# A change to a kernel

A Trainium2 kernel in raw Bass. Each change is traced through the code before it is run; then its result is given, and at the end why.

## The inputs

From the reference program:

~~~python
D_MODEL = 1024
BATCH = 1
SEQ = 256
DEPTH = 2
DEC_BATCH = 1
DEC_SEQ = 64
PAST_LEN = 256
CHUNK = 64
Q_BLOCK = 128
EPS = 1e-6
NEG_INF = -1e30
H_A = 4
DK_A = 32
DV_A = 64
GLA_RANK = 16
GLA_TAU = 16.0
H_D = 4
DK_D = 64
DV_D = 128
H_R = 4
DK_R = 64
DV_R = 64
ROPE_BASE = 10000.0
D_FF = 2816
W_GLA = H_A * DV_A
W_DIFF = H_D * DV_D
W_RET = H_R * DV_R
D_MIX = W_GLA + W_DIFF + W_RET
IN_SPLITS = (GLA_RANK, H_A * DK_A, H_A * DK_A, W_GLA, W_GLA,
             2 * H_D * DK_D, 2 * H_D * DK_D, W_DIFF,
             H_R * DK_R, H_R * DK_R, W_RET, W_RET)
D_IN = 3344
kernel_name = 'hymba_gla_diff_retention_macaron_step'
_drawn_inputs = setup_inputs
def setup_inputs(seed: int = 0) -> dict:
    key = jax.random.key(seed)
    ks = jax.random.split(key, 24)
    f32 = jnp.float32
    def nrm(k, shape, scale):
        return jax.random.normal(k, shape, f32) * scale
    def gain(k, shape):
        return 1.0 + 0.05 * jax.random.normal(k, shape, f32)
    return {
        'x_prompt': nrm(ks[0], (BATCH, SEQ, D_MODEL), 1.0),
        'x_sample': nrm(ks[1], (DEC_BATCH, DEC_SEQ, D_MODEL), 1.0),
        'cache_diff_k': nrm(ks[2], (DEPTH, DEC_BATCH, PAST_LEN, H_D, 2 * DK_D), 1.0),
        'cache_diff_v': nrm(ks[3], (DEPTH, DEC_BATCH, PAST_LEN, H_D, DV_D), 1.0),
        'state_gla': nrm(ks[4], (DEPTH, DEC_BATCH, H_A, DK_A, DV_A), 1.0),
        'state_ret': nrm(ks[5], (DEPTH, DEC_BATCH, H_R, DK_R, DV_R), 1.0),
        'ffn1_norm_pre': gain(ks[6], (DEPTH, D_MODEL)),
        'ffn1_w_up': nrm(ks[7], (DEPTH, D_MODEL, 2 * D_FF), D_MODEL ** -0.5),
        'ffn1_w_down': nrm(ks[8], (DEPTH, D_FF, D_MODEL), D_FF ** -0.5),
        'ffn1_norm_post': gain(ks[9], (DEPTH, D_MODEL)),
        'mix_norm_pre': gain(ks[10], (DEPTH, D_MODEL)),
        'w_in': nrm(ks[11], (DEPTH, D_MODEL, D_IN), D_MODEL ** -0.5),
        'w_gla_a2': nrm(ks[12], (DEPTH, GLA_RANK, H_A * DK_A), GLA_RANK ** -0.5),
        'b_gla_a': nrm(ks[13], (DEPTH, H_A * DK_A), 0.1),
        'gla_norm': gain(ks[14], (DEPTH, H_A, DV_A)),
        'diff_lambda': nrm(ks[15], (DEPTH, 4, DK_D), 0.1),
        'diff_subln': gain(ks[16], (DEPTH, DV_D)),
        'ret_norm': gain(ks[17], (DEPTH, H_R, DV_R)),
        'w_out': nrm(ks[18], (DEPTH, D_MIX, D_MODEL), D_MIX ** -0.5),
        'mix_norm_post': gain(ks[19], (DEPTH, D_MODEL)),
        'ffn2_norm_pre': gain(ks[20], (DEPTH, D_MODEL)),
        'ffn2_w_up': nrm(ks[21], (DEPTH, D_MODEL, 2 * D_FF), D_MODEL ** -0.5),
        'ffn2_w_down': nrm(ks[22], (DEPTH, D_FF, D_MODEL), D_FF ** -0.5),
        'ffn2_norm_post': gain(ks[23], (DEPTH, D_MODEL)),
    }
def setup_inputs(seed=0):
    import zlib
    import numpy as np
    out = dict(_drawn_inputs(seed))
    spreads = {}
    factors = {'diff_lambda': 3.473}
    for name, (base, spread) in spreads.items():
        noise = np.random.default_rng([zlib.crc32(name.encode()), seed]).standard_normal(out[name].shape)
        drawn = base * np.exp(spread * noise) if base else spread * noise
        out[name] = jnp.asarray(drawn.astype(out[name].dtype))
    for name, factor in factors.items():
        out[name] = (out[name] * factor).astype(out[name].dtype)
    return out
~~~

## The kernel

This version passes the check below. Parts that the changes do not touch are left out, as marked.

~~~python
from contextlib import ExitStack
import numpy as np
import concourse.bass as bass
from concourse import mybir
F32 = mybir.dt.float32
F32R = mybir.dt.float32r
U8 = mybir.dt.uint8
ACT = mybir.ActivationFunctionType
ALU = mybir.AluOpType
AX = mybir.AxisListType
P = 128
DEPTH, D, D_FF, D_IN = 2, 1024, 2816, 3344
T_P, T_S, PAST = 256, 64, 256
T = T_P + T_S
KD = D // P
KF = D_FF // P
TOK = (0, 128, 192)
EPS = 1e-6
RANK, H, DK_A, DV_A, DK_D, DV_D, DK_R, DV_R = 16, 4, 32, 64, 64, 128, 64, 64
# ... lines 20 to 26 left out
N_UP, N_DOWN, N_MIX, N_OUT = 2 * KF, 3 * KD, 27, KD
U_F1, U_MIX = 0, N_UP + N_DOWN
U_OUT = U_MIX + N_MIX
U_F2 = U_OUT + N_OUT
UNITS = U_F2 + N_UP + N_DOWN
SLOTS = 6
X_IN_BANK = (4, 5, 7)
X_BANK, Y_BANK = (0, 1, 4, 5, 7, 6), (0, 1, 4, 5, 7, 2)
G_F1, G_MIX = 0, KF + KD
G_OUT = G_MIX + N_MIX
G_F2 = G_OUT + N_OUT
GROUPS = G_F2 + KF + KD
# ... lines 39 to 52 left out
ATT = [(h, b) for h in range(H) for b in range(3)]
KEYS = (1, 2, 3)
BIAS_AT = (0, 128, 384)
OPENING = 4
WARM = (512, 512, 256)
PIECES = 8
G_BANK = tuple(v if v < OPENING + 2 else (v - OPENING - 2) % 3 for v in range(N_MIX))
G_PRIOR = tuple(max([w for w in range(v) if G_BANK[w] == G_BANK[v]], default=None) for v in range(N_MIX))
def tile_steps(v, *cuts):
    at = (0,) + cuts + (KD,)
# ... lines 63 to 69 stand in the diff
       ("level", 3), ("rot", 2), ("part", 10, 4, 8), ("part", 11, 0, 1), ("weight", 6), ("level", 4), ("rot", 3), ("part", 11, 1, 6), ("tok", 10),
       ("weight", 7), ("level", 5), ("part", 11, 6, 8), ("part", 12, 0, 3), ("gla_keys",), ("tok", 11), ("level", 6),
       ("part", 12, 3, 8), ("level", 7), ("ketok",), ("part", 13, 0, 5), ("level", 8), ("ret_dec",), ("part", 13, 5, 8),
       ("gla_state",), ("ret_kt", 0), ("part", 14, 0, 2), ("gla_o", 0), ("gla_o", 1), ("ret_kt", 1), ("part", 14, 2, 5), ("ret_s", 0),
       ("part", 14, 5, 8)]
    + [("tok", 0), ("att_s", 0)] + P8[15][:1] + [("tok", 4)] + P8[15][1:]
    + [("att_s", 1), ("att_a", 0), ("ret_s", 1)] + P8[16]
    + [("ret_state",), ("att_t", 0), ("att_s", 2), ("att_a", 1)] + P8[17][:1] + [("att_o", 0), ("ret_o", 0)] + P8[17][1:]
    + [("ret_o", 1), ("att_t", 1), ("att_s", 3), ("att_a", 2)] + P8[18][:1] + [("att_o", 1), ("ret_mu", 0)] + P8[18][1:]
    + [("ret_mu", 1), ("att_t", 2), ("att_s", 4), ("att_a", 3)] + P8[19][:1] + [("att_o", 2), ("tok", 1)] + P8[19][1:]
    + [("att_t", 3), ("tok", 5), ("att_s", 5), ("att_a", 4)] + P8[20][:1] + [("att_o", 3)] + P8[20][1:]
    + [("att_t", 4), ("att_s", 6), ("att_a", 5)] + P8[21][:1] + [("att_o", 4), ("tok", 2)] + P8[21][1:]
    + [("att_t", 5), ("squares", "g"), ("att_s", 7), ("att_a", 6)] + P8[22][:1] + [("att_o", 5), ("tok", 6)] + P8[22][1:]
    + [("att_t", 6), ("att_s", 8), ("att_a", 7)] + P8[23][:1] + [("att_o", 6), ("tok", 3), ("squares", "a")] + P8[23][1:]
    + [("att_t", 7), ("att_s", 9), ("att_a", 8), ("stat", "a"), ("root", "a")] + P8[24][:1] + [("att_o", 7), ("tok", 7)] + P8[24][1:]
    + [("att_t", 8), ("att_s", 10), ("att_a", 9)] + P8[25][:1] + [("att_o", 8), ("squares", "b")] + P8[25][1:]
    + [("att_t", 9), ("att_s", 11), ("att_a", 10)] + P8[26][:1]
    + [("att_o", 9), ("spread", 2), ("spread", 3), ("att_a", 11)] + P8[26][1:]
    + [("att_t", 10), ("stat", "b"), ("root", "b"), ("lo", 2), ("lo", 3), ("att_o", 10), ("att_t", 11), ("gates", 0), ("gates", 1),
       ("out", 0), ("spread", 0), ("spread", 1), ("att_o", 11), ("lo", 0), ("lo", 1), ("squares", "c"), ("out", 1), ("spread", 4),
       ("spread", 6), ("out", 2), ("lo", 4), ("stat", "c"), ("root", "c"), ("lo", 6), ("out", 3), ("spread", 5), ("spread", 7),
# ... lines 91 to 103 stand in the diff
            pe.append("logit")
            act += ["abs", "softplus"]
            dve.append("minus")
        elif kind == "decay":
            dve.append("decay")
        elif kind == "weight":
            act.append(f"weight{n}")
# ... lines 111 to 124 left out
        elif kind in ("gla_state", "ret_state"):
# ... lines 126 to 129 left out
        elif kind in ("gla_o", "ret_s", "ret_o"):
# ... lines 131 to 225 left out
def build(nc, ins, outs, table_at):
    ctx = ExitStack()
    with ctx:
        def sb(name, shape, dt=F32):
            return ctx.enter_context(nc.sbuf_tensor(name, shape, dt))
        def sem(name):
            return ctx.enter_context(nc.semaphore(name))
# ... lines 233 to 257 left out
        base = nc.sbuf_base
# ... lines 259 to 286 left out
        scores_r = nc.alloc_sbuf_tensor_at("scores_r", [P, H, 4, P], F32, offset=z0 + 4 * PLACE[DV[2]] * T)
        assert 4 * P * H <= (NZ - PLACE[DV[2]]) * T and 2 * KD <= PLACE[DKK[3]]
        rv_tok = place("rv_tok", [P, 3, 256])
        rk_tok = place("rk_tok", [P, 3, 256])
        dk_tok = place("dk_tok", [P, 3, H, P])
        dv_tok = place("dv_tok", [P, 3, H, P])
        gv_tok = place("gv_tok", [P, 3, 256])
        gk_tok = place("gk_tok", [P, 3, P])
        scores = place("scores", [P, H, 4, P])
        probs = place("probs", [P, 2, 4 * P])
        near = probs[:, :, :].rearrange("p s c -> p (s c)")[:, 0:H * 3 * 64].rearrange("p (h c) -> p h c", h=H)
        probs_t = place("probs_t", [P, 3, P])
        kc_t = place("kc_t", [P, H, PAST])
        vc = place("vc", [P, 2, H * P])
        decay = place("decay", [P, T])
# ... lines 302 to 315 left out
        var_h = place("var_h", [P, 2, 3])
        minus_half = place("minus_half", [P, 3])
        inv_h = place("inv_h", [P, 2, 3])
# ... lines 319 to 325 stand in the diff
        x_out = const[:, table_at["cos"][0]:table_at["cos"][0] + 3 * D].rearrange("p (i c) -> p i c", i=3)
        def half(i, hf):
            return i, slice(hf * 512, hf * 512 + 512)
        def slot(l, u):
            return (l * UNITS + u) % SLOTS
        def C(name):
            a, n = table_at[name]
            return const[:, a:a + n]
# ... lines 334 to 346 left out
        raw_in = [sem(f"raw_in{s}") for s in range(SLOTS)]
        w_hi, w_lo, w_used = sem("w_hi"), sem("w_lo"), sem("w_used")
        evac = sem("evac")
# ... lines 350 to 358 left out
        inv_out = sem("inv_out")
        rs_mm = sem("rs_mm")
        up_mul, silu, prod = sem("gate_scaled"), sem("silu_done"), sem("hidden_product")
# ... lines 362 to 368 stand in the diff
        passed = sem("passed")
        x_turn, x_turned, y_turn = sem("x_turned_on_pe"), sem("x_turned_and_copied"), sem("y_turned_on_pe")
        y_rows, y_scaled, y_last = sem("y_rows"), sem("y_rows_scaled"), sem("y_last_rows")
        x_mm = sem("x_mm")
        mem_set = sem("scores_zeroed")
# ... lines 374 to 377 left out
        def mark(who, instruction, name):
            reached[who] = reached[who] % len(MILESTONES[who]) + 1
            assert place_of[who][name] == reached[who], (who, name, MILESTONES[who][reached[who] - 1])
            instruction.then_inc(mix[who], 1)
        def after(e, l, who, name):
            e.wait_ge(mix[who], l * len(MILESTONES[who]) + place_of[who][name])
        def then_pass(e):
            e.sem_inc(passed, 1)
# ... lines 386 to 390 left out
        def _(sp):
            def load(l, u, s, src, k):
                sp.wait_ge(w_used, l * UNITS + u + 1)
# ... lines 394 to 396 left out
            def up_pair(l, u0, w_up, q, i):
                for g in range(2):
                    u = 2 * q + g
                    load(l, 6 * i + (u0 + u), slot(l, u0 + u), columns(w_up, l, bass.ds(3 * P * i + (g * D_FF + q * P), P)), KD)
# ... lines 401 to 419 left out
            sp.dma_start(const[:, P:FIRST], ins["tables"][:, P:FIRST]).then_inc(first_consts, 16)
            norms = ("ffn1_norm_post", "mix_norm_pre", "mix_norm_post", "ffn2_norm_pre", "ffn2_norm_post")
            for n, name in enumerate(norms):
                r = (n + 1) * DEPTH * KD
                sp.dma_start(par_in[r:r + DEPTH * KD, :], ins[name].rearrange("l (k p) -> (l k) p", p=P)).then_inc(par_loaded, 16)
            sp.dma_start(par_in[ROW_B:ROW_B + DEPTH, :], ins["b_gla_a"]).then_inc(par_loaded, 16)
            sp.dma_start(par_in[ROW_GLA:ROW_GLA + 2 * DEPTH, :], ins["gla_norm"].rearrange("l (j h) v -> (l j) (h v)", j=2)
                         ).then_inc(par_loaded, 16)
            sp.dma_start(par_in[ROW_ATT:ROW_ATT + DEPTH, :], ins["diff_subln"]).then_inc(par_loaded, 16)
# ... lines 429 to 431 left out
            sp.dma_start(a2[0:RANK, :, :], ins["w_gla_a2"].rearrange("l r c -> r l c")).then_inc(lam_loaded, 16)
            sp.dma_start(a2[32:32 + RANK, :, :], ins["w_gla_a2"].rearrange("l r c -> r l c")).then_inc(lam_loaded, 16)
# ... lines 434 to 436 left out
            for l in range(DEPTH):
                ffn(l, U_F1, ins["ffn1_w_up"], ins["ffn1_w_down"], 1 if l == 0 else 0)
                sp.wait_ge(w_used, l * UNITS + U_MIX + 1)
                sp.dma_start(low_rank(raw[slot(l, U_MIX)], 0), columns(ins["w_in"], l, slice(0, RANK))
                             ).then_inc(raw_in[slot(l, U_MIX)], 16)
                for v in range(1, N_MIX):
# ... lines 443 to 445 left out
                    if n in (0, 2):
                        sp.wait_ge(evac, l * GROUPS + G_MIX + RQ + n + 3)
# ... lines 448 to 468 left out
        def hi(act, l, u, i=0):
            if u >= UNITS:
                l, u = l + 1, u - UNITS
            if l < DEPTH:
                s, cols = slot(l, u), blocks_of(u) * P
                act.wait_ge(raw_in[s], 16 * i + landed(l, u))
                if u == U_MIX:
                    act.activation(low_rank(w_h[s], 0), low_rank(raw[s], 0), ACT.Copy).then_inc(w_hi, 1)
                else:
                    act.activation(w_h[s][:, 0:cols], raw[s][:, 0:cols], ACT.Copy).then_inc(w_hi, 1)
        def lo(dve, l, u, i=0):
            if u >= UNITS:
                l, u = l + 1, u - UNITS
            if l < DEPTH:
                s, cols = slot(l, u), blocks_of(u) * P
                dve.wait_ge(w_hi, 6 * i + (l * UNITS + u + 1))
# ... lines 485 to 489 left out
        def _(pool):
# ... lines 491 to 508 left out
            def dist(l, n):
# ... lines 510 to 512 left out
                v = decay[:, cols].rearrange("p (b c) -> p b c", c=2 * c)
                mark("pool", pool.tensor_tensor(wgt[n % 2][:, cols].rearrange("p (b c) -> p b c", c=2 * c), v,
                                                v[:, :, c - 1:c].broadcast_to([P, v.shape[1], 2 * c]), ALU.subtract), f"dist{n}")
            def qk(l, n):
                cols = slice(0, T_P if LEVELS[n] >= 64 else T)
                after(pool, l, "act", f"weight{n}")
# ... lines 519 to 527 left out
            for l in range(DEPTH):
# ... lines 529 to 532 left out
                if l == 0:
                    for i in range(PIECES):
                        pool.wait_ge(w_used, SLOTS + 8 + 5 * i)
                        a, b = FIRST + i * (NCONST - FIRST) // PIECES, FIRST + (i + 1) * (NCONST - FIRST) // PIECES
                        pool.dma_start(const[:, a:b], ins["tables"][:, a:b]).then_inc(tables_loaded, 16)
                    pool.wait_ge(zeroed, 2)
                    for g in range(0, P, 32):
                        rows = slice(g, g + HEAD_ROWS)
# ... lines 541 to 552 stand in the diff
                pool.memset(s0_r[:, :, :], 0.0).then_inc(zeroed, 1)
                pool.wait_ge(zeroed, 3 + l)
                for h in range(H):
                    pool.dma_start(s0_a[32 * h:32 * h + 32, h // 2, 64 * (h % 2):64 * (h % 2) + 64], ins["state_gla"][l, 0, h]
                                   ).then_inc(states_in, 16)
                for hh in range(2):
                    pool.dma_start(s0_r[64 * hh:64 * hh + 64, :, 64 * hh:64 * hh + 64],
                                   ins["state_ret"][l, 0].rearrange("(j h) d v -> h d j v", j=2)[hh]).then_inc(states_in, 16)
                pool.memset(qz[:, :, :], 0.0)
                pool.memset(minus_half[:, :], -0.5)
# ... lines 563 to 577 stand in the diff
                    elif kind == "gla_state":
                        after(pool, l, "dve", "gla_state")
                        then_pass(pool)
                        for i, name in enumerate(("prompt", "sample")):
                            pool.dma_start(outs[f"state_gla_{name}"][bass.ds(l, 1), 0].rearrange("a h d v -> (a h d) v"),
                                           st_a[:, i, :]).then_inc(st_stored, 16)
                    elif kind == "tok" and n == 7:
                        after(pool, l, "act", "tok7")
                        then_pass(pool)
                        for t, name in ((dk_tok, "k"), (dv_tok, "v")):
                            o = outs[f"new_{name}_prompt"]
                            pool.dma_start(o[bass.ds(l, 1), 0].rearrange("a (i p) h d -> p (a i) (h d)", p=P),
                                           t[:, 0:2, :, :].rearrange("p i h d -> p i (h d)")).then_inc(kv_stored, 16)
                            o = outs[f"new_{name}_sample"]
                            pool.dma_start(o[bass.ds(l, 1), 0].rearrange("a p h d -> p (a h d)"),
# ... lines 593 to 597 left out
                    elif kind == "ret_state":
                        after(pool, l, "dve", "ret_state")
                        then_pass(pool)
                        for i, name in enumerate(("prompt", "sample")):
                            pool.dma_start(outs[f"state_ret_{name}"][bass.ds(l, 1), 0].rearrange("a (j h) d v -> (a h d) j v", j=2),
# ... lines 603 to 614 left out
        def _(pe):
            pe.sem_inc(w_used, SLOTS)
# ... lines 617 to 621 left out
            def tile_part(s, bank, k0, k1, order=range(KD), xh=xn_h, xl=xn_l):
# ... lines 623 to 625 left out
                if k1 == KD:
                    mm.then_inc(w_used, 1)
            def opening_step(l, u0, n, i, order=range(KD), xh=xn_h, xl=xn_l):
# ... lines 629 to 631 left out
                pe.wait_ge(w_hi, l * UNITS + u0 + OPENING)
# ... lines 633 to 635 left out
                pe.wait_ge(w_lo, l * UNITS + u0 + OPENING)
# ... lines 637 to 640 left out
                for t in range(OPENING):
                    mm = pe.matmul(out(t), block(w_h, t), xl[:, k, :], start=False, stop=i == KD - 1)
                    if i == KD - 1:
                        mm.then_inc(w_used, 1)
# ... lines 645 to 656 left out
            def low_rank_and_next(l, n):
# ... lines 658 to 665 left out
                for t in range(2):
# ... lines 667 to 670 left out
                    mm.then_inc(w_used, 1)
            def stat_x(l, m):
                pe.wait_ge(x_sum, l * 3 + m + 1)
                pe.matmul(ps_stat[:, 0:T], C("ones").broadcast_to([P, P]), ssum[:, :], start=True, stop=True).then_inc(x_stat, 1)
# ... lines 675 to 691 left out
            def keep_busy(n):
                for _ in range(n):
                    pe.matmul(ps_stat[:, 128:384], C("ident"), const[:, 0:256], start=True, stop=True, skip_group_check=True)
            def ffn(l, u0, g0, norm, n, m):
                def up_pair(i, q, free):
                    pe.wait_ge(w_lo, 6 * i + (l * UNITS + u0 + 2 * q + 2))
                    if free:
                        pe.wait_ge(evac, 3 * i + (l * GROUPS + g0 + q - 2))
                    for g in range(2):
                        tile_part(slot(l, u0 + 2 * q + g), 2 * q + g, 0, KD)
                if l == 0 and norm == 0:
# ... lines 703 to 710 left out
                def down_pair(i):
                    for b in range(2):
                        pe.wait_ge(evac, 2 * i + (l * GROUPS + g0 + KF + b - 1))
                        for t, (a, z_) in enumerate(THIRD):
                            u = u0 + N_UP + 3 * b + t
                            pe.wait_ge(w_lo, 6 * i + (l * UNITS + u + 1))
                            pe.wait_ge(hid_lo, (l * 2 + norm // 4) * KF + z_)
                            for k in range(a, z_):
                                mm = product(ps[:, 2 + b, 0:T], slot(l, u), k - a, hid_h[:, k, :], hid_l[:, k, :], k == 0, k == KF - 1)
                            mm.then_inc(w_used, 1)
                with pe.Fori(0, KD // 2 - 1) as i:
                    down_pair(i)
                last = l == DEPTH - 1 and norm == 4
                if last:
                    pe.wait_ge(evac, l * GROUPS + g0 + KF)
                    turned(x, X_BANK, 0, KD, x_turn)
                down_pair(KD // 2 - 1)
                stat_y(l, norm // 2)
                if last:
                    pe.wait_ge(evac, l * GROUPS + g0 + KF + KD - 1)
                    pe.wait_ge(x_turned, 6)
                    turned(y, Y_BANK, 0, KD - 1, y_turn)
                    pe.wait_ge(evac, l * GROUPS + g0 + KF + KD)
# ... lines 734 to 740 stand in the diff
                        mm = pe.transpose(ps[:, banks[2 * i + k // 4], (k % 4) * P:(k % 4) * P + P], t[:, k, TOK[i]:TOK[i] + P],
                                          C("ident"))
                    if k % 4 == 3:
                        mm.then_inc(done, 1)
            def turn_x(k):
# ... lines 746 to 749 left out
                for i in (2, 0, 1):
                    mm = pe.transpose(ps[:, X_IN_BANK[k % 3], TOK[i]:TOK[i] + P], x_in[:, i, k * P:(k + 1) * P], C("ident"))
# ... lines 752 to 755 left out
            def first_step(k):
# ... lines 757 to 759 left out
                for t in range(OPENING):
                    pe.matmul(ps[:, t, 0:T], w_h[s][:, first_block(t, k)], xn_h[:, k, :], start=k == 0, stop=False)
                pe.wait_ge(w_lo if k % 2 else first_lo, s + 1)
                for t in range(OPENING):
                    pe.matmul(ps[:, t, 0:T], w_l[s][:, first_block(t, k)], xn_h[:, k, :], start=False, stop=False)
                pe.wait_ge(xn_lo, k + 1)
                for t in range(OPENING):
                    mm = pe.matmul(ps[:, t, 0:T], w_h[s][:, first_block(t, k)], xn_l[:, k, :], start=False, stop=k == KD - 1)
                if k % 2:
                    mm.then_inc(w_used, 1)
            def first_opening():
# ... lines 771 to 777 left out
                pe.transpose(ps_m[:, 2, 0:2 * KD], par_in[0:2 * KD, :], C("ident")[0:2 * KD, 0:2 * KD]).then_inc(par_mm, 1)
# ... lines 779 to 788 left out
                for t in range(OPENING, OPENING + 2):
# ... lines 790 to 798 left out
                    part(w_l[t], xn_h, 0, KD, last=True).then_inc(w_used, 1)
                    if t == OPENING:
                        pe.wait_ge(first_consts, 16)
                        pe.wait_ge(par_loaded, N_PAR)
                        pe.transpose(ps_m[:, 3, 0:ROWS], par_in[0:ROWS, :], C("ident")[0:ROWS, 0:ROWS]).then_inc(par_mm, 1)
# ... lines 804 to 816 left out
            def shared_free(l, kind, n=""):
                i = SHARED.index((kind, n))
                if i:
                    who, name = READER[SHARED[i - 1][0]]
                    after(pe, l, who, f"{name}{SHARED[i - 1][1]}")
                else:
# ... lines 823 to 835 stand in the diff
                    mark("pe", pe.matmul(ps[:, 7, 0:T], a2[:, l, :], alr[:, :], start=True, stop=True), "logit")
                elif kind == "tok":
                    pe.wait_ge(evac, l * GROUPS + G_MIX + SPLITS[n] + 2)
                    shared_free(l, kind, n)
                    for i in range(3):
                        mm = pe.transpose(bank3[:, i * P:(i + 1) * P], z[:, PLACE[SPLITS[n]], TOK[i]:TOK[i] + P], C("ident"))
                    mark("pe", mm, f"tok{n}")
                elif kind == "level":
                    if n < 8:
# ... lines 845 to 852 stand in the diff
                        todo = [(0, 3, 0)]
                    elif n == 1:
                        todo = [(1, 0, 0), (0, 2, 0)]
                    for tile, at, b in todo:
                        for h in range(H):
                            r = slice(h * 32, h * 32 + 32)
                            if n == 0:
                                out, k, q = ps_m[:, h, 3 * P:4 * P], slice(0, P), slice(P, 2 * P)
                            else:
                                s0 = TOK[tile] + 64 * b
                                t0 = s0 + 64 if n == 1 else s0
                                out, k, q = ps_m[64 * b:64 * b + 64, h, 64 * at:64 * at + 64], slice(s0, s0 + 64), slice(t0, t0 + 64)
                            mm = pe.matmul(out, ks[r, k], qs[r, q], start=True, stop=True, skip_group_check=True)
                    mark("pe", mm, f"level{n}")
                elif kind == "ketok":
                    after(pe, l, "dve", "k_end")
                    shared_free(l, kind)
                    for i in range(3):
                        mm = pe.transpose(bank3[:, i * P:(i + 1) * P], qk_w[0][:, 1, TOK[i]:TOK[i] + P], C("ident"))
# ... lines 872 to 879 left out
                elif kind == "gla_o":
                    after(pe, l, "act", "placed")
                    pe.wait_ge(states_in, (l + 1) * 96)
                    mark("pe", heads_out(5 + n, n, scores, gv_tok, s0_a, q_s[:, :]), f"gla_o{n}")
# ... lines 884 to 916 left out
                elif kind == "ret_mu":
                    after(pe, l, "dve", f"ret_o{n}")
                    shared_free(l, kind, n)
                    mark("pe", pe.matmul(bank3[:, 0:T], C("mean64"), y[:, 6 + n, :], start=True, stop=True), f"ret_mu{n}")
                elif kind == "att_s":
                    h, b = ATT[n]
                    keys = KEYS[b] * P
                    pe.wait_ge(evac, l * GROUPS + G_MIX + DKK[h] + 2)
# ... lines 925 to 929 left out
                    else:
                        both = qz[:, h % 2, T_P:T + T_S]
                        pe.matmul(ps[:, 4, 0:PAST], both, kc_t[:, h, :], start=True, stop=True, skip_group_check=True)
                        mm = pe.matmul(ps[:, 4, PAST:keys], both, k[:, TOK[2]:T], start=True, stop=True, skip_group_check=True)
                    mark("pe", mm, f"att_s{n}")
                elif kind == "att_t":
                    after(pe, l, "dve", f"att_a{n}")
                    after(pe, l, *(("act", f"att_t{n - 1}") if n else ("dve", "gla_o1")))
                    for kt in range(KEYS[ATT[n][1]]):
                        p = probs[:, n % 2, kt * P:(kt + 1) * P]
                        mm = pe.transpose(ps[:, 6, kt * P:(kt + 1) * P], p, C("ident"))
                    mark("pe", mm, f"att_t{n}")
                elif kind == "att_o":
                    h, b = ATT[n]
# ... lines 944 to 949 stand in the diff
                        mm = pe.matmul(ps[:, 7, b * P:(b + 1) * P], v, probs_t[:, kt, :], start=b == 0, stop=kt == b, skip_group_check=True)
                    mark("pe", mm, f"att_o{n}")
                elif kind == "stat":
# ... lines 953 to 959 left out
                    if n == "a":
                        for pair in SQUARE_PAIRS:
                            for q in pair:
                                half, j = ROW_AT[q][0], list(ROW_AT).index(q)
                                mm = pe.matmul(bank3[half:half + 64, 0:T], C("mean")[:, 64 * j:64 * j + 64], z[:, q, :],
                                               start=pair == SQUARE_PAIRS[0], stop=pair == SQUARE_PAIRS[-1], skip_group_check=True)
                    else:
                        for i in range(3):
                            mm = pe.matmul(ps[:, STAT_BANK[n], T + i:T + i + 1], z[:, STAT_OF[n], TOK[i]:TOK[i] + P], C("head128"), start=True, stop=True,
                                           skip_group_check=True)
                    mark("pe", mm, f"ms_{n}")
                elif kind == "spread":
# ... lines 972 to 977 left out
                    else:
                        for i in range(3):
                            mm = pe.matmul(ps[:, bank, TOK[i]:TOK[i] + P], inv_h[:, n - 4, i:i + 1].broadcast_to([P, P]), C("ident"),
                                           start=True, stop=True)
                    mark("pe", mm, f"spread{n}")
                elif kind == "out":
                    if n == 0:
                        pe.wait_ge(evac, l * GROUPS + G_MIX + N_MIX)
                        after(pe, l, "act", "tok7")
                    opening_step(l, U_OUT, 2, n, HEAD_ORDER, xw_h, xw_l)
            for l in range(DEPTH):
                ffn(l, U_F1, G_F1, 0, 0, 0)
# ... lines 990 to 992 left out
                for kind, *arg in SCHEDULE:
                    if kind == "part":
                        v, k0, k1 = arg
                        if k0 == 0:
# ... lines 997 to 1002 stand in the diff
                for v in range(OPENING, N_OUT):
                    pe.wait_ge(w_lo, l * UNITS + U_OUT + v + 1)
                    if v >= 6:
                        pe.wait_ge(evac, l * GROUPS + G_OUT + v - 5)
# ... lines 1007 to 1009 left out
                keep_busy(4)
                ffn(l, U_F2, G_F2, 4, 3, 2)
        @block.scalar
        def _(act):
            act.dma_start(const[:, 0:P], ins["tables"][:, 0:P]).then_inc(ident_loaded, 16)
            act.dma_start(par_in[0:DEPTH * KD, :], ins["ffn1_norm_pre"].rearrange("l (k p) -> (l k) p", p=P)).then_inc(gain_loaded, 16)
            for c in range(KD // 2):
                cols = slice(2 * c * P, 2 * (c + 1) * P)
                act.dma_start(x_in[64:128, 2, cols], ins["x_sample"][0, :, cols]).then_inc(x_chunk[c], 16)
            act.preload_act_table(ACT.Sqrt)
            def tile(t, k):
                return t[:, k, :] if isinstance(k, int) else t[:, bass.ds(k, 1), :].rearrange("p a t -> p (a t)")
            def split_hi(l, n, k, src, gain):
                scale = 1.0 if gain is None else gains[l][:, gain, k:k + 1]
                dst = xw_h if gain is None else xn_h
                act.activation(dst[:, k, :], src[:, k, :], ACT.Copy, scale=scale).then_inc(xn_hi, 1)
# ... lines 1026 to 1031 left out
            def first_half_hi(k):
                s, c = k // 2, slice(k % 2 * 512, k % 2 * 512 + 512)
                act.wait_ge(raw_in[s] if k % 2 else raw_first[s], 16)
                act.activation(w_h[s][:, c], raw[s][:, c], ACT.Copy).then_inc(w_hi if k % 2 else first_hi, 1)
            def pre(l, n, norm, m, u0):
                def square(k):
                    act.activation(y[:, k, :], x[:, k, :], ACT.Square).then_inc(sq_x, 1)
                for k in range(KD):
# ... lines 1040 to 1044 left out
                    split_hi(l, n, k, x, norm)
                    if l == 0 and n == 0 and k == KD - 1:
                        hi(act, l, u0 + 4)
                    if k:
                        square(k - 1)
# ... lines 1050 to 1057 stand in the diff
            def y_square(l, m, phase, bank, b, used):
                act.wait_ge(w_used, used)
                act.wait_ge(y_acc, l * 3 * (KD - 1) + (m + (phase * (KD - 1) + 1)))
                act.activation(sq[b][:, :], ps[:, bank, 0:T], ACT.Square).then_inc(y_sq, 1)
            def y_copy(l, m, i, bank, gain):
                scale = gains[l][:, gain, m:m + 1] if i is None else gains[l][:, gain, bass.ds(m, 1)]
                act.activation(tile(y, m), ps[:, bank, 0:T], ACT.Copy, scale=scale).then_inc(evac, 1)
            def ffn(l, u0, norm, n):
                f, phase = norm // 4, norm // 2
                pre(l, n, norm, phase, u0)
                act.preload_act_table(ACT.Silu)
                def up_step(i, q, ahead, late):
# ... lines 1070 to 1077 left out
                    act.activation(tile(hid_h, v), up[q][:, :], ACT.Copy).then_inc(hid_hi, 1)
# ... lines 1079 to 1084 left out
                for v in range(KF - 4, KF):
# ... lines 1086 to 1091 left out
                    act.activation(hid_h[:, v, :], up[s][:, :], ACT.Copy).then_inc(hid_hi, 1)
                d0 = u0 + N_UP
                if l == 0 and f == 0:
                    act.wait_ge(params, 2)
                with act.Fori(0, KD // 2 - 1) as i:
                    for b in range(2):
                        for t in range(2):
                            hi(act, l, d0 + 3 * b + t + 5, i)
                        y_tile(l, 2 * i + b, i, phase, 2 + b, b, norm + 1, 6 * i + (SLOTS + l * UNITS + d0 + 3 * b + 3))
# ... lines 1101 to 1103 left out
                if last:
                    for hf in range(2):
                        act.wait_ge(x_turn, hf + 1)
                        for i in range(3):
                            r, c = half(i, hf)
                            act.activation(x_out[:, r, c], ps[:, X_BANK[2 * i + hf], :], ACT.Copy).then_inc(x_turned, 1)
                for t in range(2):
                    hi(act, l, d0 + 3 * m + t + 5)
                y_tile(l, m, None, phase, 2, 0, norm + 1, SLOTS + l * UNITS + d0 + 3 * m + 3)
# ... lines 1113 to 1115 left out
                y_tile(l, m + 1, None, phase, 3, 1, norm + 1, SLOTS + l * UNITS + d0 + 3 * m + 6)
                root_y(l, phase, True)
# ... lines 1118 to 1128 stand in the diff
                    mark("act", act.activation(dst, rows3, ACT.Copy), f"tok{n}")
                elif kind == "logit":
                    after(act, l, "pe", "logit")
# ... lines 1132 to 1138 left out
                elif kind == "weight":
                    c = LEVELS[n]
                    w = wgt[n % 2][:, 0:T_P if c >= 64 else T].rearrange("p (b c) -> p b c", c=2 * c)
                    if n < 2:
                        if n == 0:
                            after(act, l, "dve", "decay")
                            refs = decay[:, 0:T_P].rearrange("p (b c) -> p b c", c=64)[:, 0:3, 63]
                            act.activation(tiny[:, 20:23], refs, ACT.Copy, scale=1.0 / 16)
                            act.activation(tiny[:, 23:26], refs, ACT.Copy, scale=-1.0 / 16)
                            act.drain()
                        for b in range(T_P // (2 * c)):
                            ref = 1 if n == 0 else 2 * b
                            for side, scale in ((0, -1.0 / 16), (1, 1.0 / 16)):
                                at = slice((2 * b + side) * c, (2 * b + side + 1) * c)
                                i = act.activation(wgt[n][:, at], decay[:, at], ACT.Exp, scale=scale,
                                                   bias=tiny[:, 20 + 3 * side + ref:21 + 3 * side + ref])
                        mark("act", i, f"weight{n}")
                    else:
                        after(act, l, "pool", f"dist{n}")
                        act.activation(w[:, :, 0:c], w[:, :, 0:c], ACT.Exp, scale=-1.0 / 16)
                        mark("act", act.activation(w[:, :, c:2 * c], w[:, :, c:2 * c], ACT.Exp, scale=1.0 / 16), f"weight{n}")
# ... lines 1160 to 1220 left out
                elif kind == "gates":
                    pair = z[:, PLACE[RG if n else GR]:PLACE[RG if n else GR] + 2, :]
                    act.wait_ge(evac, l * GROUPS + G_MIX + N_MIX)
# ... lines 1224 to 1259 left out
            for hf in range(2):
                r, c = half(2, hf)
                act.wait_ge(y_turn, hf + 1)
                act.activation(x_in[:, r, c], ps[:, Y_BANK[4 + hf], :], ACT.Copy, scale=inv[:, 2:3]).then_inc(y_scaled, 1)
# ... lines 1264 to 1269 left out
        def _(dve):
# ... lines 1271 to 1300 left out
            def lambda_final():
# ... lines 1302 to 1306 left out
                for l in range(DEPTH):
                    dve.tensor_tensor(smalls[l][:, C_LAM:C_LAM + 1], smalls[l][:, C_LAM:C_LAM + 1], C("lam")[:, l:l + 1], ALU.add)
# ... lines 1309 to 1313 left out
            def tile(t, k):
                return t[:, k, :] if isinstance(k, int) else t[:, bass.ds(k, 1), :].rearrange("p a t -> p (a t)")
# ... lines 1316 to 1331 left out
            def post(l, n, norm, copied=None):
                add_first(0)
                dve.drain()
                dve.tensor_tensor(x[:, 0, :], x[:, 0, :], y[:, 0, :], ALU.add).then_inc(x_new, 1)
# ... lines 1336 to 1341 stand in the diff
                            dve.wait_ge(evac, copied)
                        add_first(k + 3)
            def sum_x(l, m):
# ... lines 1345 to 1357 left out
            def first_begin():
                copy_x(0)
                dve.wait_ge(par_mm, 1)
                dve.tensor_copy(par[:, :, 0:KD], ps_m[:, 2, 0:2 * KD].rearrange("p (l k) -> p l k", l=DEPTH)).then_inc(params, 1)
# ... lines 1362 to 1366 left out
                lo(dve, 0, U_F1 + 4)
# ... lines 1368 to 1372 left out
                lo(dve, 0, U_F1 + 5)
# ... lines 1374 to 1384 left out
            def ffn(l, u0, g0, norm):
                f, phase = norm // 4, norm // 2
                def up_step(i, q, ahead, late):
                    v = 3 * i + q
                    dve.wait_ge(w_used, 6 * i + (SLOTS + l * UNITS + u0 + 2 * q + 2))
                    dve.tensor_tensor(gate[q][:, :], ps[:, 2 * q, 0:T], rs[:, :], ALU.mult).then_inc(up_mul, 1)
                    dve.tensor_tensor(up[q][:, :], ps[:, 2 * q + 1, 0:T], rs[:, :], ALU.mult).then_inc(evac, 1)
# ... lines 1392 to 1409 left out
                for v in range(KF - 4, KF):
                    s, u = v % 3, u0 + 2 * v
                    dve.wait_ge(w_used, SLOTS + l * UNITS + u + 2)
                    dve.tensor_tensor(gate[s][:, :], ps[:, 2 * s, 0:T], rs[:, :], ALU.mult).then_inc(up_mul, 1)
                    dve.tensor_tensor(up[s][:, :], ps[:, 2 * s + 1, 0:T], rs[:, :], ALU.mult).then_inc(evac, 1)
# ... lines 1415 to 1437 left out
                else:
                    root_y(l, phase)
                    dve.wait_ge(evac, l * GROUPS + g0 + KF + KD)
# ... lines 1441 to 1451 left out
            def mixer_step(l, kind, n):
# ... lines 1453 to 1467 left out
                elif kind == "level":
                    if n == 0:
                        dve.wait_ge(mem_set, l + 1)
# ... lines 1471 to 1615 left out
            for l in range(DEPTH):
# ... lines 1617 to 1626 left out
                def z_tile(v):
                    src = ps[:, G_BANK[v], 0:T]
                    scale = DK_A ** -0.5 if v - 1 == GQ else 0.125 if v - 1 in DQ + (RK, RK + 1) else None
                    dve.wait_ge(w_used, SLOTS + l * UNITS + U_MIX + v + 1)
                    if v == 0:
                        dve.tensor_tensor(alr[:, :], src, rs[:, :], ALU.mult).then_inc(evac, 1)
                    elif v - 1 in DQ:
# ... lines 1634 to 1637 left out
                        dve.scalar_tensor_tensor(qz[64:128, b, T + T_S:2 * T], src[64:128, 0:T_P], scale, rs[64:128, 0:T_P],
                                                 ALU.mult, ALU.mult).then_inc(evac, 1)
                    elif scale is None:
                        dve.tensor_tensor(z[:, PLACE[v - 1], :], src, rs[:, :], ALU.mult).then_inc(evac, 1)
                    else:
                        dve.scalar_tensor_tensor(z[:, PLACE[v - 1], :], src, scale, rs[:, :], ALU.mult, ALU.mult).then_inc(evac, 1)
# ... lines 1644 to 1681 left out
def kernel(**inputs):
# ... lines 1683 to 1688 left out
    arrays, ins, outs = {}, {}, {}
    for name in _INS + ["tables", "masks"]:
        a = _np.ascontiguousarray(tables if name == "tables" else masks if name == "masks" else inputs[name])
        arrays[f"in_{name}_dram"] = a
        ins[name] = nc.dram_tensor(f"in_{name}_dram", a.shape, _mybir.dt.from_np(a.dtype), kind="ExternalInput").ap()
    for name, shape in _OUTS.items():
        outs[name] = nc.dram_tensor(f"out_{name}_dram", shape, F32, kind="ExternalOutput").ap()
# ... lines 1696 to 1698 left out
~~~

## The check

Each version is built for the chip and then run in the instruction-level simulator with its race detector on. The run must end, and the outputs must be finite and agree with the reference within bounds. A version can fail by a data race, a semaphore race, a deadlock, NaN or inf, wrong values, a read of memory that it has not written, or a refusal by the build. The simulator fills memory that was never written with NaN and refuses most reads of bytes that still belong to an earlier tile.

## Change 1, to the kernel above

~~~diff
--- before.py
+++ after.py
@@ -63,7 +63,7 @@
     return [("part", v, a, b) for a, b in zip(at, at[1:])]
 P8 = {v: tile_steps(v, 4) for v in range(OPENING, N_MIX)}
 SCHEDULE = (
-    tile_steps(4, 6)[:1] + [("logit",)] + tile_steps(4, 6)[1:] + P8[5][:1] + [("decay",)] + P8[5][1:] + tile_steps(6) + [("past", 0), ("past", 1), ("weight", 0)]
+    tile_steps(4, 6)[:1] + [("logit",)] + tile_steps(4, 6)[1:] + P8[5][:1] + [("decay",)] + P8[5][1:] + tile_steps(6) + [("weight", 0)]
     + P8[7][:1] + [("weight", 1)] + P8[7][1:]
     + [("part", 8, 0, 5), ("weight", 2), ("level", 0), ("rot", 0), ("tok", 8), ("part", 8, 5, 8), ("part", 9, 0, 2), ("weight", 3), ("level", 1), ("rot", 1),
        ("tok", 9), ("part", 9, 2, 7), ("weight", 4), ("level", 2), ("part", 9, 7, 8), ("part", 10, 0, 4), ("weight", 5),
@@ -91,13 +91,10 @@
        ("out", 4), ("lo", 5), ("lo", 7), ("ahead",), ("out", 5), ("out", 6), ("out", 7)]
 )
 def milestones():
-    pe, act, dve, pool = [], [], [], []
+    pe, act, dve, pool = ["kct0", "kct1"], ["kct0", "kct1"], [], []
     for kind, *arg in SCHEDULE:
         n = arg[0] if arg else None
-        if kind == "past":
-            pe.append(f"kct{n}")
-            act.append(f"kct{n}")
-        elif kind in ("tok", "ret_kt"):
+        if kind in ("tok", "ret_kt"):
             pe.append(f"{kind}{n}")
             act.append(f"{kind}{n}")
         elif kind == "logit":
@@ -319,7 +316,8 @@
         root_a, inv_a = qz[:, 0, 0:T], qz[:, 0, T:2 * T]
         inv_2 = nc.alloc_sbuf_tensor_at("inv_2", [P, T], F32R, offset=qz0)
         assert here[0] <= nc.sbuf_usable_end, (here[0], nc.sbuf_usable_end)
-        kc_raw = scores[:, :, :, :].rearrange("p h b c -> p (h b c)")[:, 0:2 * H * P].rearrange("p (i c) -> p i c", i=2)
+        kc_raw = nc.alloc_sbuf_tensor_at("kc_raw", [P, 2, H * P], F32, offset=base + 4 * (KD + KD // 2) * T)
+        assert 2 * H * P <= KD // 2 * T
         ps = ctx.enter_context(nc.psum_tensor("ps", [P, 8, 512], F32))
         ps_g, ps_m = ps[:, 0:4, :], ps[:, 4:8, :]
         ps_stat, ps_rs = ps[:, 6, :], ps[:, 7, :]
@@ -362,7 +360,7 @@
         hid_hi, hid_lo = sem("hid_hi"), sem("hid_lo")
         y_sq = sem("y_sq")
         y_acc = sem("y_acc")
-        past_in = sem("past_in")
+        past_keys_in, past_values_in = sem("past_keys_in"), sem("past_values_in")
         kv_stored, st_stored = sem("keys_and_values_stored"), sem("states_stored")
         params = sem("params")
         y_stored = sem("y_stored")
@@ -541,12 +539,14 @@
                         pool.dma_start(pick[rows, :, :].rearrange("p a b -> p (a b)"), ins["tables"][rows, NCONST:]).then_inc(pick_loaded, 16)
                     pool.wait_ge(w_used, SLOTS + 8 + 5 * PIECES)
                     pool.dma_start(mask[:, :], ins["masks"]).then_inc(masks_loaded, 16)
+                pool.wait_ge(w_used, SLOTS + l * UNITS + U_F1 + N_UP)
+                then_pass(pool)
+                pool.dma_start(kc_raw[:, :, :], ins["cache_diff_k"][bass.ds(l, 1), 0].rearrange("a (i p) h d -> p (a i) (h d)", p=P)
+                               ).then_inc(past_keys_in, 16)
                 pool.wait_ge(w_used, SLOTS + l * UNITS + U_MIX)
                 then_pass(pool)
-                pool.dma_start(kc_raw, ins["cache_diff_k"][bass.ds(l, 1), 0].rearrange("a (i p) h d -> p (a i) (h d)", p=P)
-                               ).then_inc(past_in, 16)
                 pool.dma_start(vc[:, :, :], ins["cache_diff_v"][bass.ds(l, 1), 0].rearrange("a (i p) h d -> p (a i) (h d)", p=P)
-                               ).then_inc(past_in, 16)
+                               ).then_inc(past_values_in, 16)
                 add_y(l, 0)
                 sum_x(l, 1)
                 pool.memset(s0_a[:, :, :], 0.0)
@@ -563,15 +563,14 @@
                 pool.memset(gk_tok[:, 2, :], 0.0)
                 pool.memset(rk_tok[:, 2, :], 0.0)
                 pool.memset(near[:, :, :], 0.0)
+                after(pool, l, "pe", "kct1")
+                then_pass(pool)
+                for b, t in ((0, 0), (1, 64), (2, 0)):
+                    i = pool.memset(scores[:, :, b, t:t + 64], 0.0)
+                i.then_inc(mem_set, 1)
                 for kind, *arg in SCHEDULE:
                     n = arg[0] if arg else None
-                    if kind == "past" and n == 1:
-                        after(pool, l, "pe", "kct1")
-                        then_pass(pool)
-                        for b, t in ((0, 0), (1, 64), (2, 0)):
-                            i = pool.memset(scores[:, :, b, t:t + 64], 0.0)
-                        i.then_inc(mem_set, 1)
-                    elif kind == "weight":
+                    if kind == "weight":
                         qk(l, n)
                         if n < 6:
                             dist(l, n + 2)
@@ -734,7 +733,17 @@
                     turned(y, Y_BANK, KD - 1, KD, y_turn)
                 else:
                     spread(l, norm // 2)
-                    keep_busy(4)
+                    if norm == 0:
+                        turn_past_keys(l)
+                        keep_busy(2)
+                    else:
+                        keep_busy(4)
+            def turn_past_keys(l):
+                pe.wait_ge(past_keys_in, (l + 1) * 16)
+                for n in range(2):
+                    for h in range(H):
+                        mm = pe.transpose(ps_m[:, n, h * P:(h + 1) * P], kc_raw[:, n, h * P:(h + 1) * P], C("ident"))
+                    mark("pe", mm, f"kct{n}")
             def turned(t, banks, k0, k1, done):
                 for k in range(k0, k1):
                     for i in range(3):
@@ -823,13 +832,7 @@
                     pe.wait_ge(evac, l * GROUPS + G_MIX + OPENING)
             def mixer_step(l, kind, n):
                 bank3 = ps[:, 3, :]
-                if kind == "past":
-                    pe.wait_ge(past_in, (l + 1) * 32)
-                    pe.wait_ge(evac, l * GROUPS + G_MIX + OPENING + n + 1)
-                    for h in range(H):
-                        mm = pe.transpose(ps_m[:, n, h * P:(h + 1) * P], kc_raw[:, n, h * P:(h + 1) * P], C("ident"))
-                    mark("pe", mm, f"kct{n}")
-                elif kind == "logit":
+                if kind == "logit":
                     pe.wait_ge(evac, l * GROUPS + G_MIX + 1)
                     if l == 0:
                         pe.wait_ge(lam_loaded, 48)
@@ -845,8 +848,6 @@
                         after(pe, l, "pool", f"qk{n}")
                     if n:
                         after(pe, l, "dve", f"score{n - 1}")
-                    else:
-                        after(pe, l, "act", "kct1")
                     qs, ks = (z[:, GQ, :], z[:, GK, :]) if n == 8 else (qk_w[n % 2][:, 1, :], qk_w[n % 2][:, 0, :])
                     todo = [(tile, at, b) for at, tile in ((0, 1), (1, 2), (2, 0)) for b in range(2) if n == 2 or (at, b) != (1, 0)]
                     if n == 0:
@@ -944,6 +945,9 @@
                     after(pe, l, "act", f"att_t{n}")
                     if b == 0:
                         after(pe, l, "act", f"tok{4 + h}")
+                    elif n == 2:
+                        pe.wait_ge(past_values_in, (l + 1) * 16)
+                    if b == 0:
                         after(pe, l, "dve", f"att_o{n - 1}" if h else "ret_s1")
                     for kt in range(KEYS[b]):
                         v = vc[:, kt, h * P:(h + 1) * P] if b == 2 and kt < 2 else dv_tok[:, kt, h, :]
@@ -997,6 +1001,8 @@
                             pe.wait_ge(w_lo, l * UNITS + U_MIX + v + 1)
                             if G_PRIOR[v] is not None:
                                 pe.wait_ge(evac, l * GROUPS + G_MIX + G_PRIOR[v] + 1)
+                            if G_BANK[v] in (4, 5):
+                                after(pe, l, "act", f"kct{G_BANK[v] - 4}")
                         tile_part(slot(l, U_MIX + v), G_BANK[v], k0, k1)
                     else:
                         mixer_step(l, kind, arg[0] if arg else None)
@@ -1050,8 +1056,15 @@
                 square(KD - 1)
                 for v in (5,) if l == 0 and n == 0 else (4, 5):
                     hi(act, l, u0 + v)
+                if n == 1:
+                    past_keys(l)
                 act.preload_act_table(ACT.Sqrt)
                 root_x(l, m)
+            def past_keys(l):
+                for n in range(2):
+                    after(act, l, "pe", f"kct{n}")
+                    mark("act", act.activation(kc_t[:, :, n * P:(n + 1) * P], ps_m[:, n, :].rearrange("p (h c) -> p h c", h=H),
+                                               ACT.Copy), f"kct{n}")
             def y_tile(l, m, i, phase, bank, b, gain, used):
                 y_square(l, m, phase, bank, b, used)
                 y_copy(l, m, i, bank, gain)
@@ -1118,11 +1131,7 @@
             def mixer_step(l, kind, n):
                 bank3 = ps[:, 3, :]
                 rows3 = bank3[:, 0:3 * P].rearrange("p (i c) -> p i c", i=3)
-                if kind == "past":
-                    after(act, l, "pe", f"kct{n}")
-                    mark("act", act.activation(kc_t[:, :, n * P:(n + 1) * P], ps_m[:, n, :].rearrange("p (h c) -> p h c", h=H),
-                                               ACT.Copy), f"kct{n}")
-                elif kind == "tok":
+                if kind == "tok":
                     dst = dk_tok[:, :, n, :] if n < 4 else dv_tok[:, :, n - 4, :] if n < 8 else \
                         (gv_tok if n < 10 else rv_tok)[:, :, n % 2 * P:(n % 2 + 1) * P]
                     after(act, l, "pe", f"tok{n}")
@@ -1336,6 +1345,8 @@
                 add_first(1)
                 add_first(2)
                 for k in range(KD):
+                    if n == 1 and k == KD // 2:
+                        after(dve, l, "pe", "kct1")
                     split_lo(l, n, k, x, norm, k)
                     if k + 3 < KD:
                         if k + 3 == KD - 1 and copied is not None:
~~~

### Trace

1. Hunks in order.
- SCHEDULE drops `("past", 0), ("past", 1)`.
- `milestones()` puts kct0 and kct1 first for PE and ACT.
- `kc_raw` moves from `scores` to `base + 4 * (KD + KD // 2) * T`, with an assert.
- `past_in` splits into a keys and a values semaphore.
- Pool issues the key DMA at `U_F1 + N_UP`; the values stay at `U_MIX`.
- The Pool memset of `scores` moves ahead of the schedule loop.
- PE `ffn` with norm 0 gains `turn_past_keys` (banks 4, 5) and `keep_busy(2)`.
- The PE "past" branch goes, and level 0 loses its wait on ACT kct1.
- `att_o` n=2 waits for the values; parts in banks 4 and 5 wait for kct0/kct1.
- ACT copies to `kc_t` inside `pre`, n==1; DVE waits for PE kct1 before `split_lo` k=4.

2. New placement. T=320, so the offset is 4·12·320 = 15360 bytes past `base`. The tensor takes 2·4·128 = 1024 floats, 4096 bytes; the assert allows 4·320 = 1280 floats. It therefore covers tiles 12 to 15 of a run of T-wide fp32 tiles. The lines that place tensors at `base` (259 to 286) are left out. The new DVE wait before `split_lo` at `k == KD // 2` fits `xn_h` in tiles 0..7 and `xn_l` in 8..15, making `kc_raw` part of `xn_l[:, 4:8]`. The printed lines give no other reading that explains the guard, but they do not prove it.

3. Does the key DMA overwrite `xn_l` while ffn1 up matmuls read it? Pool waits for `SLOTS + l * UNITS + U_F1 + N_UP`. N_UP is 44, so at l=0 this is 6+44=50. PE starts with `pe.sem_inc(w_used, SLOTS)` and adds one per unit on that unit's last matmul, so 50 means all 44 up units are complete. The Trainium skill's TensorE page states that MATMULs start and complete in program order, so earlier reads are covered. Down units read `hid_h` and `hid_l`. At l=1 the value is 6+UNITS+44, again past every up unit. Pool at l=0 has already waited for 6+8+40=54, so the new wait adds nothing there. DVE's earlier `xn_l` writes precede the PE matmuls that consume them.

4. Does the next `xn_l` write come before the transposes finish reading? DVE executes `after(dve, l, "pe", "kct1")` before k=4. The kct1 mark is on the last transpose, so both halves have been read. Tiles k=0..3 are bytes 10240 to 15359 past `base`, below `kc_raw`. The `add_first` calls that run earlier target `y`, not `xn_l`. The guard is in the n==1 pass only, which is the first `xn_l` rewrite after ffn1. That closes the second side, given the layout of step 2.

5. PSUM banks 4 and 5 at the transposes: who used them last? ffn1 up pairs use banks `2 * q + g`, so q=2 fills 4 and 5; v=20 is the last such pair. DVE empties them with `up_mul` and `evac`. By the final down pair PE has waited for `evac` at `l * GROUPS + g0 + KF + b - 1` plus 2i, with i=3: at least g0+KF+5. That is beyond all 22 up evacuations, and each `evac` increment follows that pair's gate read in DVE's order. Down uses banks 2 and 3, statistics 6, and `ps_rs` 7. So banks 4 and 5 are free. Each transpose fills 128 columns, h=3 ends at 512, inside one bank; it is fp32 into fp32, an operand form the old branch also had.

6. Who may next write banks 4 and 5? The opening covers v=0..3, since parts begin at 4. `low_rank_and_next` is largely left out. Part 4 at k0=0 waits for ACT kct0 and part 5 for kct1, before `tile_part`. From v=6, G_BANK is (v-6)%3. Does level 0, writing columns 384:512 of banks 4..7, need its removed wait? PE has already met kct1 at part 5. Moreover `qk0` follows ACT's `weight0`, which follows kct1 in ACT's FIFO. The removed wait is replaced twice.

7. `kc_t` readers: `att_s` with b=2 reads it on PE. Its hidden lines 925 to 929 need not matter, since part 5 made PE wait for ACT kct1 before any `att_s`. At l=1 ACT writes `kc_t` after PE's layer-1 kct0, later in PE order than every layer-0 `att_s`. Does writing it earlier in the layer hit an overlay? `vc`, the next `place`, is already DMA-written once PE finishes ffn1, and ACT's write comes after that same point.

8. Values: `att_o` n=2 is (h 0, block 2), the first to read `vc`. It waits for `past_values_in` at 16(l+1). Later b=2 steps (5, 8, 11) come after it on PE. The `dve` wait for b==0 is kept by the second `if b == 0`. Each new semaphore takes one DMA of 16 per layer, and the layer-1 DMA is behind a `w_used` value PE reaches only after its layer-0 wait. No mixed counts.

9. Milestone order. PE: `turn_past_keys` marks kct0, kct1 in ffn1 of layer l, before "logit" and after every layer l-1 mark; `reached` wraps correctly. ffn2 has norm 4 and skips it. ACT: `past_keys` runs in `pre` with n==1. PE's ffn2 call passes n=3, so n==1 is the mixer. ACT's call sites are left out, but norms 0 and 4 pair with 0 and 3.

10. Is there a cycle? PE passes `spread(l, 0)` and waits only for the key DMA. Pool issues that after the 44th up unit, before its `U_MIX` wait. DVE at k=4 and ACT in `pre` wait for PE's kct marks, which need neither of them. ACT waits after its eight squares, so Pool's `sum_x(l, 1)` can finish. Pool then waits for PE kct1, already given. PE's opening needs `xn_lo` 5 onward, which DVE supplies after kct1. It is acyclic at both layers.

11. The `scores` memset is now earlier. Columns of heads 2 and 3 lie beyond the old `kc_raw`, so they were formerly written later. Layer l-1 readers are PE matmuls before kct1 of layer l. Neighbouring `near` in `probs` is memset at the same spot without trouble from ffn1 data, and PE's kct1 follows all ffn1 matmuls. DVE level 0 still waits for `mem_set` l+1, one increment per layer.

12. `keep_busy(2)` writes bank 6 columns 128:384 as before, only fewer. ACT's Copy before the Sqrt preload is safe: the skill's ScalarE page says copy is in every table set. One more semaphore is small against the 256 on the core, of which some are reserved, though the total is not printed. A leftover `past_in` in a hidden line cannot be seen; every printed use is replaced.

13. Weighing. No fault was found. The riskiest access is the key DMA into the assumed `xn_l[:, 4:8]`. Its start is closed by `pool.wait_ge(w_used, SLOTS + l * UNITS + U_F1 + N_UP)` and its end by `after(dve, l, "pe", "kct1")`. The remaining doubt is the unseen layout at `base`; if it differs, a data race would be met first. The forecast is a pass.

Verdict before the run: it passes the check (chance of passing: 83 in 100).

### Result

The version failed with a data race.

~~~text
PsumBankConflict: PSUM bank conflict (core 0): PE WRITE(ps) and the earlier DVE READ(ps) both use PSUM bank 5, partitions 0-31, and nothing orders them: the earlier instruction is DVE instruction #249 and engine PE is only synchronized with DVE instructions through #248.
Prior Instruction I-9150 : DVE TensorTensor wait:S[w_used]>=80 out=[dt.float32@z_69_set+1280:[[7040, 128], [1, 320]]] in=[dt.float32@ps_set+2560:[[4096, 128], [1, 320]], dt.float32@rs_set:[[320, 128], [1, 320]]] op=AluOpType.mult  update:S[evac]++1
Current Instruction I-2144 :  PE Matmult out=[dt.float32@ps_set+2944:[[4096, 128], [1, 128]]] in=[dt.float32@qk_0_86_set+20928:[[640, 32], [1, 128]], dt.float32@qk_0_86_set+20480:[[640, 32], [1, 128]]] start_tensor_calc=True stop_tensor_calc=True tile_size=(32, 128) tile_position=(32, 0) 
~~~

## Trying a fix

The prior line's w_used>=80 is 6 + 68 + v + 1 with v = 5, and ps_set+2560 is bank 5: DVE's `z_tile(5)`. The current line's ps_set+2944 is 5*512 + 384, head 1 of PE's level 0. The change deleted the "past" step's `pe.wait_ge(evac, l * GROUPS + G_MIX + OPENING + n + 1)`, which at n = 1 made PE see six mixer evacuations. Step 6 of the trace replaced only the kct1 wait. Parts 6, 7 and 8 wait for one, two and three evacuations, and `weight0` rests on the earlier decay, so nothing orders `z_tile(5)` before level 0. Bank 4 lost its fifth-evacuation wait likewise. A repair needs six evacuations before level 0. That branch is the first printed schedule step to reuse both banks; the kct transposes now precede these tiles and cannot supply it.

~~~diff
--- before.py
+++ after.py
@@ -849,4 +849,6 @@
                     if n:
                         after(pe, l, "dve", f"score{n - 1}")
+                    else:
+                        pe.wait_ge(evac, l * GROUPS + G_MIX + OPENING + 2)
                     qs, ks = (z[:, GQ, :], z[:, GK, :]) if n == 8 else (qk_w[n % 2][:, 1, :], qk_w[n % 2][:, 0, :])
                     todo = [(tile, at, b) for at, tile in ((0, 1), (1, 2), (2, 0)) for b in range(2) if n == 2 or (at, b) != (1, 0)]
~~~

The sixth mixer evacuation is `z_tile(5)`'s own increment and follows `z_tile(4)`, so banks 4 and 5 are both drained before level 0 writes. PE has already issued parts 4 and 5, and the passing kernel waited for the same count earlier, so no deadlock is expected. No space or count changes. The remaining risk is a later race hidden by the stop, over the moved `kc_raw` or the earlier `scores` memset. A pass is likely. Chance of passing: 86 in 100.

The patched version passed the check.

The run confirms that six mixer evacuations before level 0 remove the reported conflict and that no second fault shows in the check; the patched version was not run on a chip. The patch cures the fault and keeps the whole change. It gives up only an overlap of level 0 with tile 5's drain. The try sets bank 4 beside bank 5, since both lost a wait. The message shows only bank 5 unordered: PE is synchronized with DVE through #248, the instruction before `z_tile(5)`, and `z_tile(4)` comes before `z_tile(5)` on DVE. The DVE lines that call `z_tile` and part of Pool's `qk` are left out, so this order is read from the schedule and the message.

## Why change 1 failed

The deciding rule is in the Trainium skill's PSUM page: TensorE and VectorE may not access one bank and quadrant at the same time, even in disjoint columns, or there is an error and wrong data. Before the change the "past" step's second `evac` wait stood ahead of level 0 in PE's order and protected it as well as the transposes.

A chip is exposed whenever the two overlap. PE runs parts 6, 7 and most of 8 first, so an actual overlap may be rare; not run.

The trace in hindsight. Step 6 failed. It asked about level 0 and banks 4..7, but tested only the removed `after(pe, l, "act", "kct1")`, concluding "The removed wait is replaced twice". One replacement is a wait on ACT, the other a wait on Pool's `qk0`, which follows ACT's `weight0`; neither shows that DVE has read tile 5.

Step 1 noted that the PE "past" branch goes, but no step listed the `evac` wait inside it. Step 5 asked who used banks 4 and 5 before the transposes at their new place, and not who used them before level 0.

The printed schedule showed the gap: "decay" stands between `P8[5][:1]` and `P8[5][1:]`, before `z_tile(5)`. Bank 4 was still covered: the schedule puts `z_tile(4)` before "decay" on DVE, and the message has PE synchronized up to the instruction before `z_tile(5)`.

Step 13 is false in its forecast of a pass and in naming the unseen layout at `base` as the remaining doubt: the race lay in PSUM, in printed lines.

To carry over. When a block is moved or removed on an engine, list every wait that leaves its old place with it and find which later instructions relied on each. For PSUM, trace the last read or write by another engine by bank and quadrant, even where the columns are disjoint.
